# A change to a kernel

A Trainium2 kernel in Tile. Each change is traced through the code before it is run; then its result is given, and at the end why.

## The inputs

From the reference program:

~~~python
D_MODEL = 1024
BATCH = 1
SEQ = 256
DEPTH = 1
DEC_BATCH = 1
DEC_SEQ = 2048
PAST_LEN = 512
GRID_W = 64
EXPAND = 2
D_MIX = EXPAND * D_MODEL
D_SSD = D_MIX // 2
D_CONF = D_MIX - D_SSD
SSD_HEAD_DIM = 64
SSD_HEADS = D_SSD // SSD_HEAD_DIM
SSD_GROUPS = 2
HEADS_PER_GROUP = SSD_HEADS // SSD_GROUPS
D_STATE = 128
SSD_CONV_W = 5
SSD_CONV_CH = D_SSD + 2 * SSD_GROUPS * D_STATE
CHUNK = 128
N_DIR = 2
CONF_CONV_W = 31
EPS = 1e-6
I_Z = D_SSD
I_XBC = I_Z + SSD_CONV_CH
I_DT = I_XBC + N_DIR * SSD_HEADS
I_GA = I_DT + D_CONF
I_GB = I_GA + D_CONF
IN_COLS = I_GB + D_CONF
kernel_name = "hybrid_ssd_conformer_diffusion_step"
_drawn_inputs = setup_inputs
def setup_inputs(seed: int = 0) -> dict:
    key = jax.random.key(seed)
    ks = jax.random.split(key, 24)
    f32 = jnp.float32
    nrm = lambda k, shape, s: jax.random.normal(k, shape, f32) * s
    dt0 = jnp.exp(jax.random.uniform(ks[12], (DEPTH, N_DIR, SSD_HEADS), f32,
                                     np.log(1e-3).astype(np.float32), np.log(1e-1).astype(np.float32)))
    return {
        "x_prompt": nrm(ks[0], (BATCH, SEQ, D_MODEL), 1.0),
        "x_sample": nrm(ks[1], (DEC_BATCH, DEC_SEQ, D_MODEL), 1.0),
        "state_ssd": nrm(ks[2], (DEC_BATCH, DEPTH, N_DIR, SSD_HEADS, SSD_HEAD_DIM, D_STATE), 0.1),
        "c": nrm(ks[3], (DEC_BATCH, D_MODEL), 1.0),
        "c_ctx": nrm(ks[4], (D_MODEL,), 1.0),
        "w_mod": nrm(ks[5], (DEPTH, D_MODEL, 3 * D_MODEL), 0.2 * D_MODEL ** -0.5),
        "b_mod": nrm(ks[6], (DEPTH, 3 * D_MODEL), 0.02),
        "g_pre": 1.0 + nrm(ks[7], (DEPTH, D_MODEL), 0.1),
        "g_post": 1.0 + nrm(ks[8], (DEPTH, D_MODEL), 0.1),
        "w_in": nrm(ks[9], (DEPTH, D_MODEL, IN_COLS), D_MODEL ** -0.5),
        "ssd_conv_w": nrm(ks[10], (DEPTH, SSD_CONV_W, SSD_CONV_CH), SSD_CONV_W ** -0.5),
        "ssd_conv_b": nrm(ks[11], (DEPTH, SSD_CONV_CH), 0.01),
        "ssd_a_log": jnp.log(jax.random.uniform(ks[13], (DEPTH, N_DIR, SSD_HEADS), f32, 1.0, 16.0)),
        "ssd_dt_bias": dt0 + jnp.log(-jnp.expm1(-dt0)),
        "ssd_d": 1.0 + nrm(ks[14], (DEPTH, SSD_HEADS), 0.1),
        "ssd_norm_g": 1.0 + nrm(ks[15], (DEPTH, D_SSD), 0.1),
        "conf_conv_w": nrm(ks[16], (DEPTH, CONF_CONV_W, D_CONF), CONF_CONV_W ** -0.5),
        "conf_conv_b": nrm(ks[17], (DEPTH, D_CONF), 0.01),
        "conf_ln_g": 1.0 + nrm(ks[18], (DEPTH, D_CONF), 0.1),
        "conf_ln_b": nrm(ks[19], (DEPTH, D_CONF), 0.01),
        "w_out": nrm(ks[20], (DEPTH, D_MIX, D_MODEL), D_MIX ** -0.5),
    }
def setup_inputs(seed=0):
    import zlib
    import numpy as np
    out = dict(_drawn_inputs(seed))
    spreads = {}
    factors = {'state_ssd': 8.0,
     'g_post': 5.111,
     'ssd_conv_b': 3.146,
     'ssd_d': 7.882,
     'ssd_norm_g': 5.106,
     'conf_conv_b': 8.0,
     'conf_ln_g': 8.0,
     'conf_ln_b': 64.0}
    for name, (base, spread) in spreads.items():
        noise = np.random.default_rng([zlib.crc32(name.encode()), seed]).standard_normal(out[name].shape)
        drawn = base * np.exp(spread * noise) if base else spread * noise
        out[name] = __import__('jax').numpy.asarray(drawn.astype(out[name].dtype))
    for name, factor in factors.items():
        out[name] = (out[name] * factor).astype(out[name].dtype)
    return out
~~~

## The kernel

This version passes the check below.

~~~python
from contextlib import ExitStack
import concourse.bass as bass
import concourse.tile as tile
from concourse import mybir
from concourse.masks import make_identity
from concourse._compat import with_exitstack
F32 = mybir.dt.float32
F32R = mybir.dt.float32r
BF16 = mybir.dt.bfloat16
AF = mybir.ActivationFunctionType
ALU = mybir.AluOpType
MUL, ADD, SUB, MAX, MIN = ALU.mult, ALU.add, ALU.subtract, ALU.max, ALU.min
PSUM = bass.MemoryType.PSUM
DRAM = bass.MemoryType.DRAM
P = 128
D = 1024
KT = D // P
NH = 16
HD = 64
NT = 18
NCTX = 2
LAT = 2048
EPS = 1e-6
HTILES = 9
BLK = 3
BN = BLK * P
NK1 = 6
NK2 = 9
Z0, XBC0, DT0, GA0, GB0, GS0 = 0, 1024, 2560, 2592, 3616, 4640
NCT = 12
N1 = 1026
N2 = 1280
CW = 31
C_CONVW, C_CONVB, C_GPRE, C_NORMG, C_LNG, C_LNB = 0, 60, 72, 80, 88, 96
C_CONFW, C_CONFB, C_C, C_BSH, C_BSC = 104, 352, 360, 376, 384
NCOL = 392
NEG = -1.0e30
LN_FLOOR = 2.0611536181902037e-09
def merge(a, na, b, nb):
    steps, x, y = [], 0, 0
    for _ in range(na + nb):
        if y * na >= x * nb and x < na or y >= nb:
            steps.append(a)
            x += 1
        else:
            steps.append(b)
            y += 1
    return steps
def take(gen, n):
    for _ in range(n):
        yield next(gen, None)
@with_exitstack
def backbone_kernel(ctx, tc, xa, xt_in, cols, rows, wconv, conf_b, gp_row, bg_row, state0, w_mod, w_in, w_out,
                    y_ctx, y_lat, new_state):
    nc = tc.nc
    V, S, G, T, DMA = nc.vector, nc.scalar, nc.gpsimd, nc.tensor, nc.sync
    const = ctx.enter_context(tc.tile_pool(name="const", bufs=1))
    psp = ctx.enter_context(tc.tile_pool(name="psum", bufs=1, space=PSUM))
    drp = ctx.enter_context(tc.tile_pool(name="dram", bufs=1, space=DRAM))
    def bank(tag, name):
        return psp.tile([P, 512], F32, tag=tag, name=name, bufs=4)
    def dram(name, shape):
        return drp.tile(shape, F32, tag=name, name=name)
    XB = [dram(f"xb{h}", [NCT * P, n]) for h, n in ((0, N1), (1, N2))]
    HALO = dram("halo", [NCT, P, 130])
    ZS = [dram(f"zs{h}", [D, HTILES * P]) for h in range(2)]
    GL = [dram(f"gl{j}", [P, NT * P]) for j in range(KT)]
    GS = [dram(f"gs{h}", [D, HTILES * P]) for h in range(2)]
    CVC = dram("cvc", [NCTX * P, D])
    CVL = dram("cvl", [LAT, D])
    YP = [dram(f"yp{i}", [P, D]) for i in range(NT)]
    ST = [dram(f"st{i}", [P, D]) for i in range(NT)]
    LT = [dram(f"lt{h}", [HTILES * 32, P]) for h in range(2)]
    EL = [dram(f"el{h}", [HTILES * 32, P]) for h in range(2)]
    GGD = dram("ggd", [2, D])
    def xb_slice(i, c0, n):
        h = 0 if i < 8 else 1
        off = i * P if i < 2 else (258 + (i - 2) * P if i < 8 else (i - 8) * P)
        return XB[h][c0 * P:(c0 + n) * P, off:off + P].rearrange("(c p) t -> p c t", p=P)
    def chan_slice(buf, i):
        h, il = i // HTILES, i % HTILES
        return buf[h][:, il * P:(il + 1) * P].rearrange("(c p) t -> p c t", p=P)
    ident = const.tile([P, P], F32, name="ident")
    make_identity(nc, ident)
    cv = const.tile([P, NCOL], F32, name="cv")
    DMA.dma_start(cv, cols)
    nhalf = const.tile([P, 1], F32, name="nhalf")
    G.memset(nhalf, -0.5)
    ones = const.tile([P, P], F32, name="ones")
    G.memset(ones, 1.0)
    eTb = const.tile([P, NT, NH], F32, name="eTb")
    S1 = const.tile([P, 2, KT], F32, name="S1")
    SH = const.tile([P, 2, KT], F32, name="SH")
    lnq = const.tile([P, 4, KT], F32, name="lnq")
    V.tensor_scalar(lnq[:, 0, :], cv[:, C_LNG:C_LNG + 8], 0.5, None, MUL)
    V.tensor_scalar(lnq[:, 1, :], cv[:, C_LNB:C_LNB + 8], 0.5, None, MUL)
    V.tensor_scalar(lnq[:, 2, :], cv[:, C_LNG:C_LNG + 8], 0.25, None, MUL)
    V.tensor_scalar(lnq[:, 3, :], cv[:, C_LNB:C_LNB + 8], 0.25, None, MUL)
    b3 = lambda t: t.rearrange("p (h c) -> p h c", c=HD)
    bh = lambda t: t.unsqueeze(2).to_broadcast([P, 8, HD])
    def rstd_of(pool, ms, name):
        r = pool.tile([P, 1], F32, tag="rstd", name=name, bufs=4)
        G.tensor_tensor(r, ms, nhalf, ALU.pow)
        return r
    def decay_rows(dst, i, d):
        h, il = i // HTILES, i % HTILES
        r0 = il * 32 + d * NH
        for j in range(2):
            src = EL[h][r0:r0 + NH, :].rearrange("(q j) l -> j q l", j=2)[j]
            DMA.dma_start(dst[j * HD:(j + 1) * HD], src.partition_broadcast(HD))
    def state_out(d, Ssrc, pool, tag, bufs):
        for g in range(2):
            ps = bank("ss", f"so{d}{g}")
            for c in range(4):
                T.transpose(ps[:, c * P:(c + 1) * P], Ssrc[g][:, c * P:(c + 1) * P], ident)
            so = pool.tile([P, 512], F32, tag=tag, name=f"son{d}{g}", bufs=bufs)
            S.copy(so, ps)
            DMA.dma_start(new_state[d, g * 8:(g + 1) * 8].rearrange("(c h) p n -> (h p) c n", h=2),
                          so.rearrange("p (c n) -> p c n", n=P))
    def state_in(d, Sdst, st):
        DMA.dma_start(st, state0[d].rearrange("(c h) p n -> (h p) c n", h=2))
        for g in range(2):
            ps = bank("ss", f"si{d}{g}")
            for c in range(4):
                T.transpose(ps[:, c * P:(c + 1) * P], st[:, 4 * g + c, :], ident)
            S.copy(Sdst[g], ps)
    ph_h = ExitStack()
    wp = ph_h.enter_context(tc.tile_pool(name="wp", bufs=1, side="right"))
    evp = ph_h.enter_context(tc.tile_pool(name="evp", bufs=1, side="right"))
    ph_b = [ExitStack() for _ in range(BLK)]
    hps = [None] * BLK
    for b in (2, 1, 0):
        hps[b] = ph_b[b].enter_context(tc.tile_pool(name=f"hp{b}", bufs=1, side="right"))
    ph_a = ExitStack()
    pa = ph_a.enter_context(tc.tile_pool(name="pa", bufs=1))
    ph_c = ExitStack()
    cp = ph_c.enter_context(tc.tile_pool(name="cp", bufs=1, side="right"))
    def ev(name):
        return evp.tile([P, BN], F32, tag="ev", name=name, bufs=4)
    def big(name):
        return cp.tile([P, D], F32, tag="x4", name=name, bufs=3)
    def slab(name):
        return cp.tile([P, 1284], F32, tag="c5", name=name, bufs=4)
    rw = pa.tile([P, 64], F32, name="rw")
    DMA.dma_start(rw, rows[0:64].partition_broadcast(P))
    dcol = pa.tile([P, 8], F32, name="dcol")
    for j in range(2):
        DMA.dma_start(dcol[j * HD:(j + 1) * HD],
                      rows[64:80].rearrange("(q j) -> j q", j=2)[j].partition_broadcast(HD))
    nega = pa.tile([P, 32], F32, name="nega")
    S.activation(nega, rw[:, 32:64], AF.Exp)
    V.tensor_scalar(nega, nega, -1.0, None, MUL)
    triu = pa.tile([P, P], F32, name="triu")
    tril = pa.tile([P, P], F32, name="tril")
    G.affine_select(triu, ones, pattern=[[1, P]], compare_op=ALU.is_ge, fill=0.0, base=0, channel_multiplier=-1)
    G.affine_select(tril, ones, pattern=[[-1, P]], compare_op=ALU.is_ge, fill=0.0, base=0, channel_multiplier=1)
    cwh = pa.tile([P, 72], F32, name="cwh")
    V.tensor_scalar(cwh, cv[:, 0:72], 0.5, None, MUL)
    cfb2 = pa.tile([P, 8], F32, name="cfb2")
    V.tensor_scalar(cfb2, cv[:, C_CONFB:C_CONFB + 8], 2.0, None, MUL)
    wdt = pa.tile([P, KT, 32], F32, name="wdt")
    DMA.dma_start(wdt, w_in[:, DT0:DT0 + 32].rearrange("(k p) n -> p k n", p=P))
    DT = pa.tile([P, HTILES, 32], F32, name="DT")
    WB = pa.tile([P, NT, 32], F32, name="WB")
    WS = pa.tile([P, NT, 32], F32, name="WS")
    eTf = pa.tile([P, NT, NH], F32, name="eTf")
    Sf = [pa.tile([P, 512], F32, name=f"Sf{g}") for g in range(2)]
    sc = pa.tile([P, 2, 8], F32, name="sc")
    csl = cv[:, C_C:C_C + 16].rearrange("p (a k) -> p a k", k=8)
    S.activation(sc, csl, AF.Tanh, scale=0.5)
    V.tensor_scalar(sc, sc, 0.5, 0.5, MUL, ADD)
    V.tensor_tensor(sc, sc, csl, MUL)
    mps = bank("mm", "mps")
    xin = {}
    def load_x(b):
        for t in range(BLK):
            i = b * BLK + t
            xin[i] = cp.tile([P, D], F32, tag="x4", name=f"xin{i}", bufs=3)
            DMA.dma_start(xin[i], xa[i * P:(i + 1) * P, :])
    for k in range(KT):
        if k == 5:
            load_x(0)
        wm = [hps[1 + k % 2].tile([P, D], F32, tag="ab"[n], name=f"wm{k}_{n}") for n in range(2)]
        for n in range(2):
            DMA.dma_start(wm[n], w_mod[k * P:(k + 1) * P, n * D:(n + 1) * D])
        for n in range(4):
            T.matmul(mps[32 * n:32 * n + 2, :], sc[:, :, k], wm[n // 2][:, (n % 2) * 512:(n % 2 + 1) * 512],
                     start=(k == 0), stop=(k == KT - 1))
    mcol = bank("ss", "mcol")
    mrow = [slab(f"mrow{a}") for a in range(2)]
    for n in range(4):
        (V.tensor_copy if n % 2 else S.copy)(mrow[n // 2][0:2, (n % 2) * 512:(n % 2 + 1) * 512], mps[32 * n:32 * n + 2, :])
        for q in range(4):
            c = 4 * n + q
            T.transpose(mcol[:, 2 * c:2 * c + 2], mrow[n // 2][0:2, (c % 8) * P:(c % 8 + 1) * P], ident[0:2, 0:2])
    mc = mcol[:, 0:32].rearrange("p (s k a) -> p s a k", s=2, k=8)
    V.tensor_tensor(SH, mc[:, 0], cv[:, C_BSH:C_BSH + 8].unsqueeze(1).to_broadcast([P, 2, 8]), ADD)
    V.tensor_tensor(S1, mc[:, 1], cv[:, C_BSC:C_BSC + 8].unsqueeze(1).to_broadcast([P, 2, 8]), ADD)
    V.tensor_scalar(S1, S1, 1.0, None, ADD)
    V.tensor_tensor(S1, S1, cv[:, C_GPRE:C_GPRE + 8].unsqueeze(1).to_broadcast([P, 2, 8]), MUL)
    def hprep(b, out):
        hh = hps[b % 3].tile([P, KT, BN], F32R, tag="a", name=f"hh{b}")
        hl = hps[b % 3].tile([P, KT, BN], F32R, tag="b", name=f"hl{b}")
        out.append((hh, hl))
        rs = []
        if b * BLK not in xin:
            load_x(b)
        for t in range(BLK):
            i = b * BLK + t
            xt = xin.pop(i)
            junk = cp.tile([P, D], BF16, tag="junk", name=f"xj{i}", bufs=1)
            ms = evp.tile([P, 1], F32, tag="ms", name=f"ms{i}", bufs=3)
            S.activation(junk, xt, AF.Square, accum_out=ms)
            V.tensor_scalar(ms, ms, 1.0 / D, EPS, MUL, ADD)
            rs.append(rstd_of(evp, ms, f"xr{i}"))
        yield
        pr = bank("ss", f"pr{b}")
        for t in range(BLK):
            T.matmul(pr[:, t * P:(t + 1) * P], rs[t].to_broadcast([P, P]), ident, start=True, stop=True)
        pd = bank("ss", f"pd{b}")
        ts = {}
        def split(k):
            t = ts.pop(k)
            q = k % 4
            T.matmul(pd[q * 32:(q + 1) * 32, :BN], wdt[:, k, :], t, start=(k < 4), stop=(k >= 4))
            V.tensor_copy(hh[:, k, :], t)
            (V if k % 4 == 3 else G).tensor_tensor(hl[:, k, :], t, hh[:, k, :].bitcast(F32), SUB)
        for k in range(KT):
            t = ts[k] = ev(f"ht{b}_{k}")
            DMA.dma_start(t, xt_in[k * P:(k + 1) * P, b * BN:(b + 1) * BN])
            V.tensor_tensor(t, t, pr[:, :BN], MUL)
            parts = ((0, 256, 1), (256, BN, 0)) if b == 0 else ((0, BN, 0),)
            for c0, c1, a in parts:
                S.activation(t[:, c0:c1], t[:, c0:c1], AF.Identity, bias=SH[:, a, k:k + 1], scale=S1[:, a, k:k + 1])
            if k > 0:
                split(k - 1)
            yield
        split(KT - 1)
        yield
        d4 = ev(f"d4_{b}")
        S.copy(d4, pd[:, :BN])
        yield
        pt = bank("ss", f"pdt{b}")
        for t in range(BLK):
            T.transpose(pt[:, t * P:(t + 1) * P], d4[:, t * P:(t + 1) * P], ident)
        yield
        t0 = (b % BLK) * BLK
        V.tensor_reduce(DT[:, t0:t0 + BLK, :], pt[:, :BN].rearrange("p (t q h) -> p t h q", t=BLK, q=4),
                        mybir.AxisListType.X, ADD)
        yield
    def load_w(c0):
        wl = wp.tile([P, KT, P], F32R, tag="wl", name=f"wl{c0}_{len(wcols)}", bufs=3)
        wh = wp.tile([P, KT, P], F32R, tag="wh", name=f"wh{c0}_{len(wcols)}", bufs=3)
        for u in range(2):
            ks = slice(4 * u, 4 * u + 4)
            wr = wp.tile([P, 4, P], F32, tag="wr", name=f"wr{c0}_{len(wcols)}{u}", bufs=2)
            DMA.dma_start(wr, w_in[u * 512:(u + 1) * 512, c0:c0 + P].rearrange("(k p) n -> p k n", p=P))
            S.copy(wh[:, ks, :], wr)
            G.tensor_tensor(wl[:, ks, :], wr, wh[:, ks, :].bitcast(F32), SUB)
        return wh, wl
    wcols = []
    for half in range(2):
        wcols += [XBC0 + ct * P for ct in range(NCT)]
        for j in range(8):
            wcols += [GB0 + j * P, GA0 + j * P]
        wcols += [Z0 + j * P for j in range(8)] + [GS0 + j * P for j in range(8)]
    wq = []
    def next_w():
        while len(wq) < 3 and wcols:
            wq.append(load_w(wcols.pop(0)))
        return wq.pop(0)
    def mm_cm(ps, w, h):
        wh, wl = w
        hh, hl = h
        for k in range(KT):
            T.matmul(ps[:, :BN], wh[:, k, :], hh[:, k, :], start=(k == 0), stop=False)
            T.matmul(ps[:, :BN], wh[:, k, :], hl[:, k, :], start=False, stop=False)
            T.matmul(ps[:, :BN], wl[:, k, :], hh[:, k, :], start=False, stop=(k == KT - 1))
            yield
    def dt_post(half):
        n = HTILES
        sl = slice(half * n, half * n + n)
        tb = pa.tile([P, D], F32, tag="el", name=f"dtb{half}", bufs=1)
        dt = pa.tile([P, 512], F32, tag="yo", name=f"dtv{half}", bufs=1)[:, 0:n * 32].rearrange("p (i h) -> p i h", h=32)
        v = DT
        f3 = lambda t, o: t[:, o:o + n * 32].rearrange("p (i h) -> p i h", h=32)
        e, ld = WS[:, sl, :], WB[:, sl, :]
        s, q, s2 = f3(tb, 0), f3(tb, 288), f3(tb, 576)
        lc, tot, la = s, q, s2
        V.tensor_tensor(v, v, rw[:, 0:32].unsqueeze(1).to_broadcast([P, n, 32]), ADD)
        V.scalar_tensor_tensor(e, v, -1.0, v, MUL, MAX)
        S.activation(e, e, AF.Exp, scale=-1.0)
        yield
        V.tensor_scalar(s, e, 2.0, None, ADD)
        V.reciprocal(s, s)
        V.tensor_tensor(s, s, e, MUL)
        V.tensor_tensor(s2, s, s, MUL)
        V.tensor_scalar(q, s2, 1.0 / 15.0, None, MUL)
        for m in (13, 11, 9, 7, 5, 3):
            V.scalar_tensor_tensor(q, q, 1.0 / m, s2, ADD, MUL)
        V.scalar_tensor_tensor(q, q, 1.0, s, ADD, MUL)
        V.tensor_scalar(dt, v, 0.0, None, MAX)
        V.scalar_tensor_tensor(dt, q, 2.0, dt, MUL, ADD)
        V.tensor_scalar(ld, dt, LN_FLOOR, None, MAX)
        yield
        S.activation(ld, ld, AF.Ln)
        yield
        V.tensor_scalar(e, v, 20.0, 0.0, ADD, MIN)
        V.tensor_tensor(ld, ld, e, ADD)
        V.tensor_tensor(la, dt, nega.unsqueeze(1).to_broadcast([P, n, 32]), MUL)
        yield
        pc = bank("ss", f"pc{half}")
        pt = bank("ss", f"pt{half}")
        for d, mat in ((0, triu), (1, tril)):
            T.matmul(pc[:, d * n * NH:(d + 1) * n * NH], mat, la[:, :, d * NH:(d + 1) * NH], start=True, stop=True)
        T.matmul(pt[:, 0:n * 32], ones, la, start=True, stop=True)
        yield
        for d in range(2):
            V.tensor_copy(lc[:, :, d * NH:(d + 1) * NH],
                          pc[:, d * n * NH:(d + 1) * n * NH].rearrange("p (i h) -> p i h", h=NH))
        V.tensor_copy(tot, pt[:, 0:n * 32].rearrange("p (i h) -> p i h", h=32))
        V.tensor_tensor(ld, ld, lc, SUB)
        V.tensor_tensor(e, ld, tot, ADD)
        S.activation(e, e, AF.Exp)
        S.activation(eTf[:, sl, :], tot[:, :, 0:NH], AF.Exp)
        S.activation(eTb[:, sl, :], tot[:, :, NH:32], AF.Exp)
        yield
        lcf = tb[:, 0:288]
        for a in range(3):
            w = min(4, n - 4 * a) * 32
            pl = bank("ss", f"pl{half}{a}")
            T.transpose(pl[:w, 0:P], lcf[:, a * P:a * P + w], ident)
            lr = ev(f"lr{half}{a}")
            V.tensor_copy(lr[:w, 0:P], pl[:w, 0:P])
            S.activation(lr[:w, P:2 * P], pl[:w, 0:P], AF.Exp)
            DMA.dma_start(LT[half][a * P:a * P + w, :], lr[:w, 0:P])
            DMA.dma_start(EL[half][a * P:a * P + w, :], lr[:w, P:2 * P])
        yield
    def xbc_unit(half, ct, hb, tails):
        w = next_w()
        raw = slab(f"raw{half}_{ct}")
        if half == 0:
            G.memset(raw[:, 0:2], 0.0)
            G.memset(raw[:, 258:260], 0.0)
        else:
            DMA.dma_start(raw[:, 0:130], HALO[ct])
            G.memset(raw[:, 1282:1284], 0.0)
        for b in range(BLK):
            ps = bank("mm", f"xp{half}_{ct}_{b}")
            yield from mm_cm(ps, w, hb[b])
            if half == 0 and b == 0:
                S.copy(raw[:, 2:258], ps[:, 0:256])
                S.copy(raw[:, 260:388], ps[:, 256:384])
            else:
                o = (4 if half == 0 else 130) + b * BN
                S.copy(raw[:, o:o + BN], ps[:, 0:BN])
        tails.append(conv5(half, ct, raw))
    def conv5(half, ct, raw):
        n = N1 if half == 0 else N2
        a = slab(f"cva{half}_{ct}")
        S.activation(a[:, :n], raw[:, 0:n], AF.Identity, bias=cwh[:, C_CONVB + ct:C_CONVB + ct + 1],
                     scale=cwh[:, ct * 5:ct * 5 + 1])
        if half == 0:
            DMA.dma_start(HALO[ct], raw[:, 1026:1156])
        yield
        for t in range(1, 5):
            V.scalar_tensor_tensor(a[:, :n], raw[:, t:t + n], cwh[:, ct * 5 + t:ct * 5 + t + 1], a[:, :n], MUL, ADD)
        yield
        S.activation(raw[:, :n], a[:, :n], AF.Tanh)
        yield
        V.scalar_tensor_tensor(a[:, :n], raw[:, :n], 1.0, a[:, :n], ADD, MUL)
        DMA.dma_start(XB[half][ct * P:(ct + 1) * P, :], a[:, :n])
        yield
    def xbc_phase(half, hb, prep, dtp):
        tails = []
        def tail_step():
            if tails and next(tails[0], 0) == 0:
                tails.pop(0)
                if tails:
                    next(tails[0], 0)
        first = [xbc_unit(half, ct, hb, tails) for ct in range(2)]
        for b in range(BLK):
            for u in first:
                for _ in range(8):
                    next(u)
                    if b < BLK - 1:
                        next(prep, None)
        for u in first:
            next(u, None)
        m = 0
        for _ in chain(xbc_unit(half, ct, hb, tails) for ct in range(2, NCT)):
            m += 1
            if m % 5 == 0:
                tail_step()
            if m % 14 == 7:
                next(dtp, None)
        while tails:
            tail_step()
            next(dtp, None)
        for _ in dtp:
            pass
    def gab_unit(half, j, hb):
        wb = next_w()
        wa = next_w()
        for b in range(BLK):
            pg = bank("mm", f"gb{half}_{j}_{b}")
            yield from mm_cm(pg, wb, hb[b])
            th = ev(f"gth{half}_{j}_{b}")
            S.activation(th, pg[:, :BN], AF.Tanh, scale=0.5)
            pa_ = bank("mm", f"ga{half}_{j}_{b}")
            yield from mm_cm(pa_, wa, hb[b])
            V.scalar_tensor_tensor(th, th, 1.0, pa_[:, :BN], ADD, MUL)
            o = (half * BLK + b) * BN
            DMA.dma_start(GL[j][:, o:o + BN], th)
    def silu_unit(half, c0, dst, j, hb):
        w = next_w()
        for b in range(BLK):
            ps = bank("mm", f"sp{half}_{c0}_{j}_{b}")
            yield from mm_cm(ps, w, hb[b])
            th = ev(f"sth{half}_{c0}_{j}_{b}")
            S.activation(th, ps[:, :BN], AF.Tanh, scale=0.5)
            V.scalar_tensor_tensor(th, th, 1.0, ps[:, :BN], ADD, MUL)
            DMA.dma_start(dst[half][j * P:(j + 1) * P, b * BN:(b + 1) * BN], th)
    def gate_rows():
        acc = [slab(f"gacc{a}") for a in range(2)]
        for k in range(KT):
            wg = big(f"wg{k}")
            DMA.dma_start(wg, w_mod[k * P:(k + 1) * P, 2 * D:3 * D])
            for a in range(2):
                if k == 0:
                    V.tensor_scalar(acc[a][:, :D], wg, sc[:, a, 0:1], None, MUL)
                else:
                    V.scalar_tensor_tensor(acc[a][:, :D], wg, sc[:, a, k:k + 1], acc[a][:, :D], MUL, ADD)
            yield
        br = [slab("bgr0")[0:1, :D], slab("bgr1")[0:1, :D]]
        DMA.dma_start(br[0], bg_row)
        DMA.dma_start(br[1], gp_row)
        for a in range(2):
            for n in range(2):
                ps = bank("ss", f"gp{a}{n}")
                cs = slice(n * 512, (n + 1) * 512)
                T.matmul(ps[0:1, :], ones[:, 0:1], acc[a][:, cs], start=True, stop=True)
                o = big(f"gr{a}{n}")[0:1, :512]
                V.tensor_tensor(o, ps[0:1, :], br[0][:, cs], ADD)
                V.tensor_tensor(o, o, br[1][:, cs], MUL)
                DMA.dma_start(GGD[a:a + 1, cs], o)
        yield
    def ctx_conv(j):
        g = big(f"cg{j}")
        G.memset(g[:, 0:15], 0.0)
        G.memset(g[:, 271:286], 0.0)
        DMA.dma_start(g[:, 15:271], GL[j][:, 0:256])
        yield
        acc = g[:, 512:768]
        w0 = C_CONFW + j * CW
        V.tensor_scalar(acc, g[:, 0:256], cv[:, w0:w0 + 1], cfb2[:, j:j + 1], MUL, ADD)
        for t in range(1, CW):
            V.scalar_tensor_tensor(acc, g[:, t:t + 256], cv[:, w0 + t:w0 + t + 1], acc, MUL, ADD)
            if t % 6 == 0:
                yield
        ps = bank("ss", f"cps{j}")
        for t in range(2):
            T.transpose(ps[:, t * P:(t + 1) * P], acc[:, t * P:(t + 1) * P], ident)
        o = g[:, 768:1024]
        S.mul(o, ps[:, :256], 0.5)
        DMA.dma_start(CVC[:, j * P:(j + 1) * P].rearrange("(t p) c -> p t c", p=P),
                      o.rearrange("p (t c) -> p t c", c=P))
        yield
    def lat_conv(j, lp, kbuf):
        cbb = lp.tile([P, HD], F32, tag="cbb", name=f"cbb{j}", bufs=2)
        for h in range(2):
            c0 = j * P + h * 64
            DMA.dma_start(cbb[h * 64:(h + 1) * 64], conf_b[c0:c0 + 64].partition_broadcast(64))
        kd = lp.tile([P, 32, 32], F32, tag="kd", name=f"kd{j}", bufs=1)
        for c4 in range(4):
            src = bass.AP(tensor=wconv.tensor, offset=(j * 4 + c4) * 64 * 32, ap=[[32, 32], [1, 1024]])
            DMA.dma_start(kd[c4 * 32:(c4 + 1) * 32].rearrange("p r g -> p (r g)"), src)
        x = lp.tile([P, 32, 64], F32, tag="cx", name=f"cx{j}", bufs=1)
        src = GL[j][:, 256:].rearrange("(g c) (r w) -> c r g w", c=4, w=64)
        for c4 in range(4):
            DMA.dma_start(x[c4 * 32:(c4 + 1) * 32], src[c4])
        def expand(u):
            kt = kbuf[u % 2]
            for c4 in range(4):
                rs = slice(c4 * 32, (c4 + 1) * 32)
                src = kd[rs].rearrange("p r (h u q) -> u p h q r", h=2, u=4)[u]
                for h in range(2):
                    eng = S.copy if c4 % 2 else V.tensor_copy
                    eng(kt[rs, h * 4:(h + 1) * 4, rs], src[:, h])
        vt = lp.tile([P, 32, HD], F32, tag="cvv", name=f"cvv{j}", bufs=1)
        yield
        expand(0)
        yield
        for u in range(4):
            kt = kbuf[u % 2]
            ps = bank("ss", f"cp{j}_{u}")
            for q in range(4):
                for h in range(2):
                    T.matmul(ps[h * 64:(h + 1) * 64, q * P:(q + 1) * P], x[:, h * 16 + u * 4 + q, :], kt[:, h * 4 + q, :],
                             start=True, stop=True)
            if u < 3:
                expand(u + 1)
            yield
            V.scalar_tensor_tensor(vt[:, ::-1, u * 16:(u + 1) * 16].rearrange("p r c -> p c r"),
                                   ps.rearrange("p (c r) -> p c r", r=32), 0.5,
                                   cbb[:, u * 16:(u + 1) * 16].unsqueeze(2).to_broadcast([P, 16, 32]), MUL, ADD)
        for h in range(2):
            c0 = j * P + h * 64
            DMA.dma_start(CVL[:, c0:c0 + 64].rearrange("(r w) c -> w r c", w=64), vt[h * 64:(h + 1) * 64])
        yield
    def pass_a(i):
        half, il = i // HTILES, i % HTILES
        xT = pa.tile([P, 8, P], F32, tag="xT", name=f"xT{i}", bufs=1)
        DMA.dma_start(xT, xb_slice(i, 0, 8))
        bc = pa.tile([P, 4, P], F32, tag="bc", name=f"bc{i}", bufs=2)
        DMA.dma_start(bc, xb_slice(i, 8, 4))
        el = None
        if i != 0:
            el = pa.tile([P, 8, P], F32, tag="el", name=f"el{i}", bufs=1)
            decay_rows(el, i, 0)
        E = {}
        def load_lb(g, hq):
            for d in range(2):
                lb = pa.tile([P, 4, P], F32, tag=f"lb{d}", name=f"lb{i}{g}{hq}{d}", bufs=4)
                r0 = il * 32 + d * NH + g * 8 + hq * 4
                DMA.dma_start(lb.rearrange("p h l -> p (h l)"),
                              LT[half][r0:r0 + 4, :].rearrange("h l -> (h l)").partition_broadcast(P))
                E[g, hq, d] = lb
        def mask(g, hq):
            for d in range(2):
                sg = 1 - 2 * d
                G.affine_select(E[g, hq, d], E[g, hq, d], pattern=[[0, 4], [sg, P]], compare_op=ALU.is_ge, fill=NEG,
                                base=0, channel_multiplier=-sg)
        def decay(g, hq):
            for d in range(2):
                lb = E[g, hq, d]
                c = d * NH + g * 8 + hq * 4
                for h in range(4):
                    S.activation(lb[:, h, :], lb[:, h, :], AF.Exp, bias=WB[:, i, c + h:c + h + 1])
        def mix(g, hq):
            a = E[g, hq, 0]
            V.tensor_tensor(a, a, E[g, hq, 1], ADD)
            V.tensor_tensor(a, a, cb[:, g, :].unsqueeze(1).to_broadcast([P, 4, P]), MUL)
        xt, px, py, pst, po = {}, {}, {}, {}, {}
        def x_in(g):
            px[g] = bank("ss", f"px{i}{g}")
            for c in range(4):
                T.transpose(px[g][:, c * P:(c + 1) * P], xT[:, 4 * g + c, :], ident)
        def x_out(g):
            xt[g] = pa.tile([P, 512], F32, tag="xt", name=f"xt{i}{g}", bufs=2)
            S.copy(xt[g], px[g])
        xw = {}
        def weigh(g):
            for d in range(2):
                xw[g, d] = pa.tile([P, 512], F32, tag="xw", name=f"xw{i}{g}{d}", bufs=2)
                c = d * NH + g * 8
                V.tensor_tensor(b3(xw[g, d]), b3(xt[g]), bh(WS[:, i, c:c + 8]), MUL)
        def diag(g, hq):
            if hq == 0:
                py[g] = bank("ss", f"py{i}{g}")
            for t in range(4):
                h = hq * 4 + t
                j, q = h % 2, h // 2
                T.matmul(py[g][j * HD:(j + 1) * HD, q * P:(q + 1) * P], xt[g][:, h * HD:(h + 1) * HD],
                         E[g, hq, 0][:, t, :], start=True, stop=True)
        def off(g):
            if i != 0:
                po[g] = bank("ss", f"po{i}{g}")
                for q in range(4):
                    T.matmul(po[g][:, q * P:(q + 1) * P], Sf[g][:, q * P:(q + 1) * P], bc[:, 2 + g, :],
                             start=True, stop=True)
        def state(g, d):
            pst[g, d] = bank("ss", f"pst{i}{g}{d}")
            T.matmul(pst[g, d], bt[:, g, :], xw[g, d], start=True, stop=True)
        def carry(g):
            if i != 0:
                G.tensor_tensor(b3(Sf[g]), b3(Sf[g]), bh(eTf[:, i, g * 8:(g + 1) * 8]), MUL)
                w = pa.tile([P, 4, P], F32, tag="yo", name=f"yo{i}{g}", bufs=1)
                V.tensor_tensor(w, po[g].rearrange("p (q l) -> p q l", l=P), el[:, 4 * g:4 * g + 4, :], MUL)
                po[g] = w
                V.tensor_tensor(Sf[g], Sf[g], pst[g, 0], ADD)
            else:
                V.tensor_copy(Sf[g], pst[g, 0])
        def keep(g):
            sb = pa.tile([P, 512], F32, tag="sb", name=f"sb{i}{g}", bufs=1)
            S.copy(sb, pst[g, 1])
            DMA.dma_start(ST[i][:, g * 512:(g + 1) * 512], sb)
        yg = {}
        def skip(g):
            yg[g] = pa.tile([P, 4, P], F32, tag="yg", name=f"yg{i}{g}", bufs=2)
            G.tensor_tensor(yg[g], xT[:, 4 * g:4 * g + 4, :],
                            dcol[:, 4 * g:4 * g + 4].unsqueeze(2).to_broadcast([P, 4, P]), MUL)
        def close(g):
            y = yg[g]
            V.tensor_tensor(y, y, py[g].rearrange("p (q l) -> p q l", l=P), ADD)
            if i != 0:
                G.tensor_tensor(y, y, po[g], ADD)
            DMA.dma_start(YP[i][:, g * 512:(g + 1) * 512], y.rearrange("p q l -> p (q l)"))
        load_lb(0, 0)
        yield
        pb = bank("ss", f"pb{i}")
        for g in range(2):
            T.transpose(pb[:, g * P:(g + 1) * P], bc[:, g, :], ident)
        for g in range(2):
            T.matmul(pb[:, (2 + g) * P:(3 + g) * P], bc[:, g, :], bc[:, 2 + g, :], start=True, stop=True)
        x_in(0)
        mask(0, 0)
        load_lb(0, 1)
        yield
        bt = pa.tile([P, 2, P], F32, tag="bt", name=f"bt{i}", bufs=1)
        cb = pa.tile([P, 2, P], F32, tag="cb", name=f"cb{i}", bufs=1)
        S.copy(bt, pb[:, 0:256])
        S.copy(cb, pb[:, 256:512])
        x_out(0)
        decay(0, 0)
        x_in(1)
        mask(0, 1)
        load_lb(1, 0)
        yield
        weigh(0)
        mix(0, 0)
        x_out(1)
        decay(0, 1)
        mask(1, 0)
        skip(0)
        load_lb(1, 1)
        yield
        diag(0, 0)
        off(0)
        state(0, 0)
        mix(0, 1)
        decay(1, 0)
        mask(1, 1)
        skip(1)
        yield
        diag(0, 1)
        state(0, 1)
        carry(0)
        weigh(1)
        mix(1, 0)
        decay(1, 1)
        yield
        diag(1, 0)
        off(1)
        state(1, 0)
        keep(0)
        close(0)
        mix(1, 1)
        yield
        diag(1, 1)
        state(1, 1)
        carry(1)
        yield
        keep(1)
        close(1)
        yield
        if i == NCTX - 1:
            state_out(0, Sf, pa, "yo", 1)
            state_in(0, Sf, big("sti0").rearrange("p (q n) -> p q n", n=P))
            yield
    def scan(tiles):
        gens = [pass_a(i) for i in tiles]
        live, t = [], 0
        while gens or live:
            if gens and t % 6 == 0:
                live.append(gens.pop(0))
            for g in list(live):
                if next(g, 0) == 0:
                    live.remove(g)
            t += 1
            yield
    def interleave(blocks, side, n):
        done = 0
        total = len(side)
        for a, _ in enumerate(blocks):
            want = min(total, -(-total * (a + 1) // n))
            while done < want:
                next(side[done], None)
                done += 1
        while done < total:
            next(side[done], None)
            done += 1
    def chain(gens):
        for g in gens:
            yield from g
    def run(gen):
        for _ in gen:
            pass
    def post(half, nb):
        return chain([gab_unit(half, j, hb) for j in range(8)] + [silu_unit(half, Z0, ZS, j, hb) for j in range(8)]
                     + [silu_unit(half, GS0, GS, j, hb) for j in range(nb)])
    hb = []
    run(hprep(0, hb))
    xbc_phase(0, hb, chain([hprep(1, hb), hprep(2, hb)]), dt_post(0))
    extra = chain([gate_rows()] + [ctx_conv(j) for j in range(8)])
    interleave(post(0, 6), merge(scan(range(8)), 51, extra, 9 + 8 * 7), 90 * 8)
    hb2 = []
    last = [silu_unit(0, GS0, GS, 6, hb), silu_unit(0, GS0, GS, 7, hb)]
    prep = hprep(3, hb2)
    for b in range(BLK):
        for u in last:
            for _ in range(8):
                next(u)
                if b > 0:
                    next(prep, None)
    for u in last:
        run(u)
    run(prep)
    hb = hb2
    xbc_phase(1, hb, chain([hprep(4, hb), hprep(5, hb)]), dt_post(1))
    ph_c.close()
    ph_l = ExitStack()
    lp = ph_l.enter_context(tc.tile_pool(name="lp", bufs=1, side="right"))
    kbuf = [lp.tile([P, 8, P], F32, name=f"kbuf{u}") for u in range(2)]
    for u in range(2):
        G.memset(kbuf[u], 0.0)
    blocks = post(1, 5)
    extra = chain([lat_conv(j, lp, kbuf) for j in range(8)])
    sc_ = scan(range(8, NT))
    run(take(blocks, 32))
    interleave(take(blocks, 32), [sc_] * 4, 32)
    interleave(take(blocks, 70 * 8), merge(sc_, 59, extra, 8 * 6), 70 * 8)
    run(sc_)
    run(extra)
    ph_l.close()
    ph_a.close()
    ph_1 = ExitStack()
    wo1 = ph_1.enter_context(tc.tile_pool(name="wo1", bufs=1))
    p0 = ph_1.enter_context(tc.tile_pool(name="p0", bufs=1))
    WH, WL = {}, {}
    def load_wo(k, pool):
        wl = pool.tile([P, D], F32R, name=f"wol{k}", tag=f"wol{k}")
        wh = pool.tile([P, D], F32R, name=f"woh{k}", tag=f"woh{k}")
        wr = p0.tile([P, D], F32, tag=("yh", "yl")[k % 2], name=f"wst{k}", bufs=2)
        DMA.dma_start(wr, w_out[k * P:(k + 1) * P, :])
        if k < 8:
            g = cv[:, C_NORMG + k:C_NORMG + k + 1]
            S.activation(wh, wr, AF.Copy, scale=g)
            V.scalar_tensor_tensor(wl, wr, g, wh.bitcast(F32), MUL, SUB)
        else:
            S.copy(wh, wr)
            (G if k % 2 else V).tensor_tensor(wl, wr, wh.bitcast(F32), SUB)
        WH[k], WL[k] = wh, wl
    y8 = lambda t: t.rearrange("p (q l) -> p q l", l=P)
    Sb = [p0.tile([P, 512], F32, name=f"Sb{g}") for g in range(2)]
    def ytile(name):
        return p1.tile([P, 8, P], F32, tag="y", name=name, bufs=2)
    def ssd_pre(i, first):
        ct = p0.tile([P, 2, P], F32, tag="ct", name=f"ct{i}", bufs=1)
        DMA.dma_start(ct, xb_slice(i, 10, 2))
        y = ytile(f"y{i}")
        DMA.dma_start(y.rearrange("p q l -> p (q l)"), YP[i])
        z = p1.tile([P, 8, P], F32, tag="z", name=f"z{i}", bufs=1)
        DMA.dma_start(z, chan_slice(ZS, i))
        if not first:
            el = p1.tile([P, 8, P], F32, tag="el", name=f"elb{i}", bufs=1)
            decay_rows(el, i, 1)
        for g in range(2):
            gs = slice(4 * g, 4 * g + 4)
            st = p1.tile([P, 512], F32, tag="st", name=f"stl{i}{g}", bufs=1)
            DMA.dma_start(st, ST[i][:, g * 512:(g + 1) * 512])
            if not first:
                po = bank("ss", f"qo{i}{g}")
                for q in range(4):
                    T.matmul(po[:, q * P:(q + 1) * P], Sb[g][:, q * P:(q + 1) * P], ct[:, g, :], start=True, stop=True)
                V.tensor_tensor(el[:, gs, :], el[:, gs, :], y8(po), MUL)
                V.tensor_tensor(y[:, gs, :], y[:, gs, :], el[:, gs, :], ADD)
                G.tensor_tensor(b3(Sb[g]), b3(Sb[g]), bh(eTb[:, i, g * 8:(g + 1) * 8]), MUL)
                G.tensor_tensor(Sb[g], Sb[g], st, ADD)
            else:
                V.tensor_copy(Sb[g], st)
        V.tensor_tensor(y, y, z, MUL)
        S.activation(z, y, AF.Square)
        G.tensor_tensor(z[:, 0:4, :], z[:, 0:4, :], z[:, 4:8, :], ADD)
        G.tensor_tensor(z[:, 0:2, :], z[:, 0:2, :], z[:, 2:4, :], ADD)
        G.tensor_tensor(z[:, 0, :], z[:, 0, :], z[:, 1, :], ADD)
        return y, z
    def ssd_norm(i, yz):
        y, z = yz
        pm = bank("ss", f"pm{i}")
        T.matmul(pm[:, 0:1], z[:, 0, :], ones[:, 0:1], start=True, stop=True)
        ms = p1.tile([P, 1], F32, tag="ms", name=f"yms{i}", bufs=2)
        V.tensor_scalar(ms, pm[:, 0:1], 1.0 / D, 4.0 * EPS, MUL, ADD)
        r = rstd_of(p1, ms, f"yr{i}")
        return y, r, pm
    def ssd_scale(i, yrp):
        y, r, pm = yrp
        T.matmul(pm[:, P:2 * P], r.to_broadcast([P, P]), ident, start=True, stop=True)
        V.tensor_tensor(y, y, pm[:, P:2 * P].unsqueeze(1).to_broadcast([P, 8, P]), MUL)
        return ssd_hl(i, y)
    def ssd_hl(i, y):
        yh = p0.tile([P, 8, P], F32R, tag="yh", name=f"yh{i}", bufs=2)
        yl = p0.tile([P, 8, P], F32R, tag="yl", name=f"yl{i}", bufs=2)
        S.copy(yh, y)
        V.tensor_tensor(yl, y, yh.bitcast(F32), SUB)
        return yh, yl
    for k in range(6):
        load_wo(k, wo1)
        run(take(blocks, 6))
    state_in(1, Sb, p0.tile([P, 8, P], F32, tag="yl", name="sti1", bufs=2))
    p1 = ph_1.enter_context(tc.tile_pool(name="p1", bufs=1))
    order = list(range(NT - 1, NCTX - 1, -1)) + [1, 0]
    gg = {}
    def load_gg(a):
        t = p3.tile([P, D], F32, tag="gg", name=f"gg{a}", bufs=1)
        DMA.dma_start(t, GGD[a].partition_broadcast(P))
        gg[a] = t
    def conf_pre(i):
        n = p2.tile([P, D], F32, tag="cn", name=f"cn{i}", bufs=1)
        DMA.dma_start(n, CVC[i * P:(i + 1) * P, :] if i < 2 else CVL[(i - 2) * P:(i - 1) * P, :])
        bs = p2.tile([P, 12], F32, tag="bs", name=f"bs{i}", bufs=2)
        for h in range(2):
            V.bn_stats(bs[:, 6 * h:6 * h + 6], n[:, h * 512:(h + 1) * 512])
        mv = p2.tile([P, 2], F32, tag="mv", name=f"mv{i}", bufs=2)
        V.bn_aggr(mv, bs)
        V.tensor_scalar(mv[:, 1:2], mv[:, 1:2], EPS, None, ADD)
        r = rstd_of(p2, mv[:, 1:2], f"cr{i}")
        V.tensor_scalar(n, n, mv[:, 0:1], r, SUB, MUL)
        return n
    def conf_act(i, n):
        gs = p2.tile([P, 8, P], F32, tag="gs", name=f"gsl{i}", bufs=1)
        DMA.dma_start(gs, chan_slice(GS, i))
        v = p2.tile([P, 8, P], F32, tag="v", name=f"v{i}", bufs=1)
        for g in range(2):
            ps = bank("ss", f"ct{i}{g}")
            th = p2.tile([P, 4, P], F32, tag="th", name=f"th{i}{g}", bufs=1)
            for c in range(4):
                k = 4 * g + c
                T.transpose(ps[:, c * P:(c + 1) * P], n[:, k * P:(k + 1) * P], ident)
            for c in range(4):
                k = 4 * g + c
                pc = ps[:, c * P:(c + 1) * P]
                S.activation(th[:, c, :], pc, AF.Tanh, bias=lnq[:, 1, k:k + 1], scale=lnq[:, 0, k:k + 1])
                V.tensor_scalar(v[:, k, :], pc, lnq[:, 2, k:k + 1], lnq[:, 3, k:k + 1], MUL, ADD)
            o = slice(4 * g, 4 * g + 4)
            V.scalar_tensor_tensor(v[:, o, :], th, 1.0, v[:, o, :], ADD, MUL)
            V.tensor_tensor(v[:, o, :], v[:, o, :], gs[:, o, :], MUL)
        return v
    def conf_hl(i, v):
        ph = p2.tile([P, 8, P], F32R, tag="ph", name=f"ph{i}", bufs=1)
        pl = p2.tile([P, 8, P], F32R, tag="pl", name=f"pl{i}", bufs=1)
        S.copy(ph, v)
        V.tensor_tensor(pl, v, ph.bitcast(F32), SUB)
        return ph, pl
    def out_part(pso, hl, k0, k1):
        a, b = hl
        for k in range(k0, k1):
            for m, (lhs, w) in enumerate(((a, WH[k]), (a, WL[k]), (b, WH[k]))):
                for n in range(2):
                    T.matmul(pso[n], lhs[:, k % 8, :], w[:, n * 512:(n + 1) * 512],
                             start=(k == 0 and m == 0), stop=(k == 15 and m == 2))
    def finish(i, pso):
        x = p3.tile([P, D], F32, tag="xr", name=f"xr{i}", bufs=1)
        DMA.dma_start(x, xa[i * P:(i + 1) * P, :])
        o = p3.tile([P, D], F32, tag="o", name=f"o{i}", bufs=1)
        ms = p3.tile([P, 2], F32, tag="ms2", name=f"oms{i}", bufs=2)
        for n in range(2):
            S.activation(o[:, n * 512:(n + 1) * 512], pso[n], AF.Square, accum_out=ms[:, n:n + 1])
        V.tensor_tensor(ms[:, 0:1], ms[:, 0:1], ms[:, 1:2], ADD)
        V.tensor_scalar(ms[:, 0:1], ms[:, 0:1], 1.0 / D, EPS, MUL, ADD)
        r = rstd_of(p3, ms[:, 0:1], f"or{i}")
        g = gg[1 if i < NCTX else 0]
        for n in range(2):
            cs = slice(n * 512, (n + 1) * 512)
            V.scalar_tensor_tensor(o[:, cs], pso[n], r, g[:, cs], MUL, MUL)
        V.tensor_tensor(o, o, x, ADD)
        dst = y_ctx[i * P:(i + 1) * P, :] if i < NCTX else y_lat[(i - NCTX) * P:(i - NCTX + 1) * P, :]
        DMA.dma_start(dst, o)
    pso = {}
    def banks(i):
        pso[i] = [bank("mm", f"op{i}_{q}") for q in range(2)]
    i = order[0]
    wo2 = ph_1.enter_context(tc.tile_pool(name="wo2", bufs=1))
    run(take(blocks, 6))
    yz = ssd_pre(i, False)
    run(take(blocks, 6))
    load_wo(6, wo2)
    run(blocks)
    last = [silu_unit(1, GS0, GS, j, hb) for j in range(5, 8)]
    for b in range(BLK):
        for u in last:
            run(take(u, 8))
        if b == 0:
            yr = ssd_norm(i, yz)
            ph_b[0].close()
            wo3 = ph_1.enter_context(tc.tile_pool(name="wo3", bufs=1))
            for k in range(7, 10):
                load_wo(k, wo3)
        if b == 1:
            yh = ssd_scale(i, yr)
            ph_b[1].close()
            p2 = ph_1.enter_context(tc.tile_pool(name="p2", bufs=1))
            n = conf_pre(i)
    for u in last:
        run(u)
    v = conf_act(i, n)
    ph_b[2].close()
    ph_h.close()
    p3 = ph_1.enter_context(tc.tile_pool(name="p3", bufs=1))
    wo4 = ph_1.enter_context(tc.tile_pool(name="wo4", bufs=1, side="right"))
    for k in range(10, 16):
        load_wo(k, wo4)
    load_gg(0)
    yz = ssd_pre(order[1], False)
    for a, i in enumerate(order):
        nxt = order[a + 1] if a + 1 < NT else None
        pt = conf_hl(i, v)
        banks(i)
        out_part(pso[i], yh, 0, 3)
        if nxt is not None:
            n = conf_pre(nxt)
        out_part(pso[i], yh, 3, 8)
        out_part(pso[i], pt, 8, 10)
        if nxt is not None:
            yr = ssd_norm(nxt, yz)
            v = conf_act(nxt, n)
        out_part(pso[i], pt, 10, 12)
        if nxt is not None:
            yh = ssd_scale(nxt, yr)
        out_part(pso[i], pt, 12, 16)
        if a + 2 < NT:
            yz = ssd_pre(order[a + 2], order[a + 2] == NCTX - 1)
        if i == 1:
            load_gg(1)
        finish(i, pso[i])
    state_out(1, Sb, p1, "st", 1)
    ph_1.close()
_SHAPES = [((NCTX * P, D), "float32"), ((LAT, D), "float32"), ((2, NH, HD, P), "float32")]
def kernel(**inputs):
    import numpy as np
    import concourse.bacc as _bacc
    from concourse.bass_utils import run_bass_kernel_spmd as _run
    a = {k: np.asarray(v) for k, v in inputs.items()}
    chan = lambda v, n: v.reshape(n, P).T
    cols = np.concatenate(
        [
            a["ssd_conv_w"][0].T.reshape(NCT, P, 5).transpose(1, 0, 2).reshape(P, NCT * 5),
            chan(a["ssd_conv_b"][0], NCT),
            chan(a["g_pre"][0], 8),
            chan(a["ssd_norm_g"][0], 8),
            chan(a["conf_ln_g"][0], 8),
            chan(a["conf_ln_b"][0], 8),
            a["conf_conv_w"][0].T.reshape(8, P, CW).transpose(1, 0, 2).reshape(P, 8 * CW),
            chan(a["conf_conv_b"][0], 8),
            chan(a["c"][0], 8),
            chan(a["c_ctx"], 8),
            chan(a["b_mod"][0, :D], 8),
            chan(a["b_mod"][0, D:2 * D], 8),
        ],
        axis=1,
    )
    wpad = np.zeros((D, 64), a["conf_conv_w"].dtype)
    wpad[:, 16:16 + CW] = a["conf_conv_w"][0].T
    wconv = wpad.reshape(8, 32, 4, 64).transpose(0, 2, 3, 1)
    xa = np.concatenate([a["x_prompt"][0], a["x_sample"][0]], axis=0)
    arrays = {
        "xa": xa,
        "xt": xa.T,
        "cols": cols,
        "rows": np.concatenate([a["ssd_dt_bias"][0].reshape(-1), a["ssd_a_log"][0].reshape(-1), a["ssd_d"][0]]),
        "wconv": wconv,
        "conf_b": a["conf_conv_b"][0],
        "gp_row": a["g_post"],
        "bg_row": a["b_mod"][:, 2 * D:],
        "state0": a["state_ssd"][0, 0],
        "w_mod": a["w_mod"][0],
        "w_in": a["w_in"][0],
        "w_out": a["w_out"][0],
    }
    arrays = {f"in_{k}": np.ascontiguousarray(v) for k, v in arrays.items()}
    nc = _bacc.Bacc("TRN2", target_bir_lowering=False, num_devices=1)
    args = [nc.dram_tensor(k, v.shape, mybir.dt.from_np(v.dtype), kind="ExternalInput").ap() for k, v in arrays.items()]
    for i, (shape, dtype) in enumerate(_SHAPES):
        args.append(nc.dram_tensor(f"out_{i}", shape, mybir.dt.from_np(np.dtype(dtype)), kind="ExternalOutput").ap())
    with tile.TileContext(nc) as tc:
        backbone_kernel(tc, *args)
    r = _run(nc, [arrays], core_ids=[0])
    o = [r.results[0][f"out_{i}"] for i in range(3)]
    return o[0].reshape(1, NCTX * P, D), o[1].reshape(1, LAT, D), o[2].reshape(1, 1, 2, NH, HD, P)
~~~

## The check

Each version is built for the chip and then run in the instruction-level simulator with its race detector on. The run must end, and the outputs must be finite and agree with the reference within bounds. A version can fail by a data race, a semaphore race, a deadlock, NaN or inf, wrong values, a read of memory that it has not written, or a refusal by the build. The simulator fills memory that was never written with NaN and refuses most reads of bytes that still belong to an earlier tile. Tile gives a tile its slot at its first write; tiles of one tag take their slots in the order in which the code first writes them, while other ready work may be reordered; a deadlock over slots is found when the kernel is built.

## Change 1, to the kernel above

~~~diff
--- before.py
+++ after.py
@@ -24,8 +24,7 @@
 HTILES = 9
 BLK = 3
 BN = BLK * P
-NK1 = 6
-NK2 = 9
+NF = 3
 Z0, XBC0, DT0, GA0, GB0, GS0 = 0, 1024, 2560, 2592, 3616, 4640
 NCT = 12
 N1 = 1026
@@ -254,7 +253,7 @@
         for u in range(2):
             ks = slice(4 * u, 4 * u + 4)
             wr = wp.tile([P, 4, P], F32, tag="wr", name=f"wr{c0}_{len(wcols)}{u}", bufs=2)
-            DMA.dma_start(wr, w_in[u * 512:(u + 1) * 512, c0:c0 + P].rearrange("(k p) n -> p k n", p=P))
+            (nc.scalar if len(wcols) < 4 else DMA).dma_start(wr, w_in[u * 512:(u + 1) * 512, c0:c0 + P].rearrange("(k p) n -> p k n", p=P))
             S.copy(wh[:, ks, :], wr)
             G.tensor_tensor(wl[:, ks, :], wr, wh[:, ks, :].bitcast(F32), SUB)
         return wh, wl
@@ -378,7 +377,7 @@
                 tails.pop(0)
                 if tails:
                     next(tails[0], 0)
-        first = [xbc_unit(half, ct, hb, tails) for ct in range(2)]
+        first = [xbc_unit(half, ct, hb, tails) for ct in range(NF)]
         for b in range(BLK):
             for u in first:
                 for _ in range(8):
@@ -388,7 +387,7 @@
         for u in first:
             next(u, None)
         m = 0
-        for _ in chain(xbc_unit(half, ct, hb, tails) for ct in range(2, NCT)):
+        for _ in chain(xbc_unit(half, ct, hb, tails) for ct in range(NF, NCT)):
             m += 1
             if m % 5 == 0:
                 tail_step()
~~~

### Trace

1. The hunks in order:
   - Constants: `NK1`, `NK2` removed, `NF = 3` added.
   - `load_w`: the `wr` load is issued from `nc.scalar` when `len(wcols) < 4`. It touches tags `wr`, `wh`, `wl`.
   - `xbc_phase`: `first` has `NF` = 3 units instead of 2. It touches tag `c5` (`slab`, bufs=4), tag `mm`, and the pace of `prep`.
   - `xbc_phase`: the chained units run over `range(NF, NCT)`, so ct 3..11.

2. Constants. Do the removed names have readers? The printed kernel uses neither `NK1` nor `NK2`. `NF` is set at module level before use. Units 0..2 and 3..11 cover all 12 channels once, so `wcols` is still popped in channel order.

3. The scalar-issued load. `wr` is F32 and the `w_in` slice is F32, so there is no cast and no transpose. The Trainium skill (DMA: Bandwidth & Descriptors) allows plain copies from SP and ACT. It also says two DMAs are not ordered by their queue, but here the next reader is `S.copy(wh[:, ks, :], wr)` on a tracked tile, so Tile places a completion wait. `len(wcols)` is tested after the pop, so only the last four column groups change queue. Legal.

4. Weights with three interleaved units: can three slots jam? Unit 0's `next_w` loads w0, w1, w2 and pops w0. Unit 1 pops w1 and queues w3; unit 2 pops w2 and queues w4. The slots hold w0, w1, w2, exactly what the three units need. w3 needs w0's release, which follows unit 0's matmuls of b=2; those need only resident weights and `hb`. No cycle.

5. `prep` pace. Each `hprep` yields 1+8+1+1+1+1 = 13 times, so two give 26 steps. At b=0 there are now 3·8 = 24 `next(prep)` calls: `hprep(1)` is finished and `hprep(2)` is started. At b=1 the remaining steps run, before b=2 reads `hb[2]`. At b=1, `hb[1]` is complete. This closes.

6. Banks of tag `mm`: each block's bank is evacuated by the `S.copy` before that unit moves on. The units are stepped eight yields at a time, and the copy of one block is emitted at the next resume, so up to three banks are pending. At unit 0's next block a fourth is not needed first: its resume emits the old copy, then asks for a new bank. Four suffice.

7. Slabs of tag `c5`, four slots. The earlier `mrow0` and `mrow1` are last read by the transposes into `mcol`, which need none of the new slabs, so they free. Half 0 first writes: each unit does `G.memset(raw[:, 0:2], 0.0)` at its first `next`. The order is raw0, raw1, raw2: three slots.

8. What can free raw0? Its unit ends with `tails.append(conv5(half, ct, raw))`, and a generator does no work until stepped. Its readers are the activation into `a`, the taps `raw[:, t:t + n]`, the HALO store, the Tanh write to `raw`, and the final `V.scalar_tensor_tensor(a[:, :n], raw[:, :n], ...)`. All are in `conv5(0)`.

9. Chained loop. At m=1, unit 3 has already run `raw = slab(...)` and its memset, so raw3 takes slot four. `tail_step` first fires at m=5: `conv5(0)` makes `a = slab("cva0_0")`, whose first write is the activation. Now raw0, raw1, raw2, raw3 hold all four slots.

10. Does any of the four come free without cva0? raw0 ends at accesses that read or write `a` = cva0. raw1, raw2, raw3 each end inside their own `conv5`, which needs cva1, cva2, cva3; these are first written after cva0 in the same tag. Reordering other ready work does not help, since raw3 is written in code before cva0 and tag order is kept. cva0 waits for a slot, and every slot waits for cva0 directly or behind it.

11. Old count as a check: raw0, raw1, raw2 (m=1), cva0 (m=5) make four. `conv5(0)` steps at 5, 10, 15, 20, so raw0 and cva0 are complete before raw3 is asked for at m=25. Then raw1, raw2, raw3, cva1 make four again. The old version sat exactly at the limit; the third leading unit adds one slab.

12. Half 1 has the same order of slabs and would jam likewise, but half 0 is met first.

13. Weighing: the remaining places close, and the slab cycle holds on every schedule. The forecast is a slot deadlock in tag `c5`, found while the kernel is built, at the first write of cva0_0.

Verdict before the run: it deadlocks (chance of passing: 3 in 100).

### Result

The version deadlocked.

~~~text
DeadlockException: Deadlock detected!
Tile wg3_2091 (needed by I-2092, InstDMACopy from kernel.py::427) is waiting for a slot of tag 'x4' of pool 'cp' (bufs=3); all of that tag's slots are held by wg0_1925, wg1_1950, wg2_2016.
Tile cva0_0_896 (needed by I-897, InstActivation from kernel.py::360) is waiting for a slot of tag 'c5' of pool 'cp' (bufs=4); all of that tag's slots are held by raw0_0_413, raw0_1_528, raw0_2_625, raw0_3_877.
Tile wr2176_780_1343 (needed by I-1344, InstDMACopy from kernel.py::256) is waiting for a slot of tag 'wr' of pool 'wp' (bufs=2); all of that tag's slots are held by wr2048_790_1211, wr2048_791_1215.
Tile wh2048_79_1210 (needed by I-1213, InstTensorCopy from kernel.py::257) is waiting for a slot of tag 'wh' of pool 'wp' (bufs=3); all of that tag's slots are held by wh1664_82_868, wh1792_81_990, wh1920_80_1096.
Tile xp0_5_1_1143 (needed by I-1144, InstMatmult from kernel.py::275) is waiting for a slot of tag 'mm' of pool 'psum' (bufs=4); all of that tag's slots are held by xp0_4_0_1002, xp0_4_1_1036, xp0_4_2_1066, xp0_5_0_1108.
Tile lb1000_2391 (needed by I-2392, InstDMACopy from kernel.py::525) is waiting for a slot of tag 'lb0' of pool 'pa' (bufs=4); all of that tag's slots are held by lb0000_1901, lb0010_1991, lb0100_2066, lb0110_2140.
Tile el2_2964 (needed by I-2965, InstDMACopy from kernel.py::109) is waiting for a slot of tag 'el' of pool 'pa' (bufs=1); all of that tag's slots are held by el1_2388.
Tile lb2001_2969 (needed by I-2970, InstDMACopy from kernel.py::525) is waiting for a slot of tag 'lb1' of pool 'pa' (bufs=4); all of that tag's slots are held by lb1001_2393, lb1011_2513, lb1101_2618, lb1111_2697.
If the tiles on a line above must be live at the same time, raise bufs= for their tag or give some of them another tag.
  line 974, in kernel: with tile.TileContext(nc) as tc:
~~~

## Trying a fix

Steps 9 and 10 found this: the message's `cva0_0_896` of tag `c5` (bufs=4) waits on `raw0_0_413`, `raw0_1_528`, `raw0_2_625` and `raw0_3_877`. The repair must emit all of channel tile 0's convolution before `raw0_3` is written, keeping `NF = 3`.

~~~diff
--- before.py
+++ after.py
@@ -387,4 +387,6 @@
         for u in first:
             next(u, None)
+        for _ in range(4):
+            tail_step()
         m = 0
         for _ in chain(xbc_unit(half, ct, hb, tails) for ct in range(NF, NCT)):
~~~

Four steps emit every access of `raw0_0` and `cva0_0`, so both are free before `raw0_3`. Then `cva0_1` comes at m=5 and ends at 20, and `raw0_4` with `cva0_2` comes at 25; later tails take 20 steps against 24 per unit, so at most four slabs are live. Half 1 follows the same count. No space is added. The weight and bank tags interleaved by three units remain the risk. Chance of passing: 91 in 100.

The patched version passed the check.

The run confirms that the build now orders both halves and the outputs pass; the version was not run on a chip. The patch cures the fault and keeps `NF = 3`. It gives up spreading the first tail's steps over the next unit's matmuls. "must emit all of channel tile 0's convolution" is too strong: by count, `cva0_0` written before `raw0_3` suffices. The shared loop also mends half 1. The scalar-issued load was not tested alone.

## Why change 1 failed

The deciding rule is the stated Tile slot rule: a tile takes its slot at its first write, in code order within a tag. A tail's output tile in the same tag therefore has to come before the tile that would take the last slot, because the earlier tiles are released only through it. With two leading units the first tail's output came ahead of the fourth input slab, so the four slots were just enough.

On a chip. The build stops while the instructions are being ordered, so no program exists and nothing reaches a chip.

The trace in hindsight. The forecast was right; steps 9 and 10 decided it.

No further count is in doubt. Recounted: 13 yields per `hprep`, 24 `prep` calls at b=0, and 24 yields per unit, so that raw3 formerly came at m=25, after `conv5(0)` had emitted its last segment at m=20.

The patched version keeps `NF` at three, so the doubts closed in steps 4 to 6 on weights, `prep` pace and banks are settled for the check. Step 12's second jam, in half 1, was not reached in the failing version. The patched version lacks it, since the added steps stand in `xbc_phase` and serve both halves.

To carry over. When a change starts more interleaved units before their deferred tails run, count the live tiles of the shared tag in order of first write, including the tail's own output tile that the release of the earlier ones depends on.
